# A change to a kernel

A Trainium2 kernel in raw Bass. Each change is traced through the code before it is run; then its result is given, and at the end why.

## The inputs

From the reference program:

~~~python
D_MODEL = 1024
BATCH = 1
SEQ = 256
DEPTH = 2
N_BIAS_HEADS = 8
N_BUCKETS = 32
MAX_DISTANCE = 128
Q_BLOCK = 128
NEG = -1e30
EPS = 1e-6
N_HEADS_A = 8
HEAD_DIM_A = 64
MOBA_BLOCK = 256
MOBA_TOPK = 3
LRU_WIDTH = D_MODEL // 2
LRU_BLOCKS = 8
LRU_BLOCK = LRU_WIDTH // LRU_BLOCKS
CONV_WIDTH = 4
LRU_C = 8.0
N_HEADS_C = 8
HEAD_DIM_C = D_MODEL // N_HEADS_C
N_KV_GROUPS = 2
HEADS_PER_GROUP = N_HEADS_C // N_KV_GROUPS
CMP_LEN = 32
CMP_STRIDE = 16
CMP_HIDDEN = 256
SEL_BLOCK = 64
SEL_TOPK = 16
WINDOW = 512
SEL_FORCE = 1e4
D_FF = 4 * D_MODEL
N_EVEN = (DEPTH + 1) // 2
N_ODD = DEPTH // 2
AB_IN = 3 * N_HEADS_A * HEAD_DIM_A + 2 * LRU_WIDTH
AB_OUT = N_HEADS_A * HEAD_DIM_A + LRU_WIDTH
C_KV = N_KV_GROUPS * HEAD_DIM_C
C_IN = N_HEADS_C * HEAD_DIM_C + 6 * C_KV + 3 * N_HEADS_C
C_OUT = N_HEADS_C * HEAD_DIM_C
kernel_name = 'hybrid_moba_rglru_nsa_trunk'
~~~

The reference program's inputs, by name, type and shape:

~~~text
x: float32 [1, 256, 1024]
rel_bias: float32 [32, 8]
ab_w_in: float32 [1, 1024, 2560]
ab_conv_w: float32 [1, 4, 512]
ab_conv_b: float32 [1, 512]
ab_w_rg: float32 [1, 8, 64, 64]
ab_b_rg: float32 [1, 512]
ab_w_ig: float32 [1, 8, 64, 64]
ab_b_ig: float32 [1, 512]
ab_lru_lambda: float32 [1, 512]
ab_w_out: float32 [1, 1024, 1024]
c_w_in: float32 [1, 1024, 2584]
c_cmp_pos_k: float32 [1, 32, 128]
c_cmp_pos_v: float32 [1, 32, 128]
c_cmp_k_w1: float32 [1, 4096, 256]
c_cmp_k_w2: float32 [1, 256, 128]
c_cmp_v_w1: float32 [1, 4096, 256]
c_cmp_v_w2: float32 [1, 256, 128]
c_w_out: float32 [1, 1024, 1024]
norm_mix_pre: float32 [2, 1024]
norm_mix_post: float32 [2, 1024]
norm_mlp_pre: float32 [2, 1024]
norm_mlp_post: float32 [2, 1024]
w_up: float32 [2, 1024, 4096]
w_down: float32 [2, 4096, 1024]
~~~

## The kernel

This version passes the check below. Parts that the changes do not touch are left out, as marked.

~~~python
import math
from contextlib import ExitStack
import numpy as np
import concourse.bass as bass
from concourse import mybir
F32 = mybir.dt.float32
F32R = mybir.dt.float32r
ALU = mybir.AluOpType
ACT = mybir.ActivationFunctionType
AX = mybir.AxisListType
P = 128
T = 256
TT = T // P
# ... lines 14 to 16 left out
HEADS = 8
# ... lines 18 to 22 left out
W = 512
CT = W // P
TAPS = 4
LRU_C = 8.0
DH_A = 64
DH_C = 128
GROUPS = 2
PER_GROUP = HEADS // GROUPS
CMP_LEN = 32
CMP_STRIDE = 16
NC = (T - CMP_LEN) // CMP_STRIDE + 1
CMP_HIDDEN = 256
NPAD = 32
BUCKETS = 32
# ... lines 37 to 41 left out
QS = (QS_A, QS_B, QS_C, QS_D)
# ... lines 43 to 49 left out
JOBS = 3 * HEADS
# ... lines 51 to 61 left out
def cmp_keys(i):
    return ((i + 1) * P - CMP_LEN) // CMP_STRIDE + 1
# ... lines 64 to 70 left out
KCMP_STEP, VCMP_STEP = (1 + next(s for s, units in FILL1.items() if (c, 1) in units) for c in (CMPK + 3, CMPV + 3))
def trunk(nc, x_in, w_stream, gains, lru_vec, lru_gate, rel_bias, bias_select, ident_in, gate_w,
          cmp_pos, cmp_w2, out):
    with ExitStack() as ctx:
        def sb(name, shape, dt=F32):
            return ctx.enter_context(nc.sbuf_tensor(name, shape, dt))
        def sem(name):
            return ctx.enter_context(nc.semaphore(name))
        raw = sb("raw", [P, RING, CHUNK])
        w_hi = sb("w_hi", [P, RING, CHUNK], F32R)
        w_lo = sb("w_lo", [P, RING, CHUNK], F32R)
        x = sb("x", [P, TT, D])
        tok = sb("tok", [P, TT, D])
        t_hi = sb("t_hi", [P, KT, T], F32R)
        t_lo = sb("t_lo", [P, KT, T], F32R)
        gain = sb("gain", [P, 2, D])
        toep = sb("toep", [P, HEADS, 3 * P])
        qT = sb("qT", [P, HEADS, T])
        kT = sb("kT", [P, 4, T])
        v = sb("v", [P, TT, W])
        xr = sb("xr", [P, CT, T + TAPS - 1])
        xc = tok[:, :, W:]
        decay = qT[:, CT:, :]
        def xc_tile(t):
            return xc[:, t // 2, (t % 2) * T:(t % 2 + 1) * T]
        def pairs(buf):
            return buf[:, :, :].rearrange("p (a b) t -> p a (b t)", a=2)
        rg = sb("rg", [P, CT, T])
        ig = sb("ig", [P, CT, T])
        lgate = ig[:, :, :].rearrange("p a t -> p (a t)").rearrange("p (w t n) -> p w t n", w=2, t=CT)
        mixb = sb("mixb", [P, CT, T])
        relu, square = rg[:, 0:2, :], rg[:, 2:4, :]
        cmp_in = rg
# ... lines 104 to 113 stand in the diff
        junk = sneg[:, :, :].rearrange("p a n -> p (a n)").bitcast(mybir.dt.bfloat16)[:, 0:D]
# ... lines 115 to 120 stand in the diff
        coef = sb("coef", [P, 2 * JOBS])
        stat = sb("stat", [P, 2, 4, 4 * TT])
        lvec = sb("lvec", [P, CT, 8])
        sp = sb("sp", [P, 6, CT])
        ident = sb("ident", [P, P])
        one_root = sb("one_root", [P, 1])
        table = sb("table", [BUCKETS + 1, HEADS])
        select = decay[0:BUCKETS + 1, 0:2, :].rearrange("p a t -> p (a t)")[:, 0:3 * P - 1]
        ext = mixb[0:HEADS, 0:2, :].rearrange("p a t -> p (a t)")[:, 0:3 * P - 1]
        xr_flat, ig_flat = (b[:, :, :].rearrange("p a t -> p (a t)") for b in (xr, ig))
        w2 = xr_flat[:, 2 * CMP_HIDDEN:2 * CMP_HIDDEN + 4 * P].rearrange("p (w t n) -> p w t n", w=2, t=2)
        gw = ig_flat[:, 0:KT * 3 * HEADS].rearrange("p (k n) -> p k n", k=KT)
        pos = ig_flat[:, CMP_LEN * GROUPS * NC:CMP_LEN * (GROUPS * NC + 2)].rearrange("p (w l) -> p w l", w=2)
        gw_hi = sb("gw_hi", [P, KT, 3 * HEADS], F32R)
        gw_lo = sb("gw_lo", [P, KT, 3 * HEADS], F32R)
        gates = sb("gates", [P, TT, 3 * HEADS])
        hkT = sb("hkT", [P, 2, GROUPS * NC])
        kcmp = lvec[:, :, :].rearrange("p t v -> p (t v)")[:, 0:GROUPS * NC]
        vcmp = ig_flat.rearrange("p (g n) -> p g n", g=GROUPS)
        cst = sb("cst", [P, TT, 4, HEADS])
        acc = ctx.enter_context(nc.psum_tensor("acc", [P, 4, 512], F32))
        wk = [ctx.enter_context(nc.psum_tensor(f"wk{i}", [P, 512], F32)) for i in range(4)]
        ext_dram = nc.dram_tensor("bias_rows", [HEADS, P, 3 * P - 1], F32, kind="Internal").ap()
        landed = [sem(f"landed{i}") for i in range(RING)]
        hi_ready, lo_ready = sem("hi_ready"), sem("lo_ready")
        half_done = sem("half_done")
        x_landed = [sem("x_landed0"), sem("x_landed1")]
        gain_landed = [sem("gain_post_landed"), sem("gain_pre_landed")]
        lru_landed, nsa_landed, small_landed, table_landed = (sem("lru_landed"), sem("nsa_landed"), sem("ident_landed"),
                                                              sem("table_landed"))
        ext_stored, toep_landed, out_stored = sem("ext_stored"), sem("toep_landed"), sem("out_stored")
        cleared, table_one, zeros = sem("cleared"), sem("table_one"), sem("zeros")
        ext_done, ext_read = sem("ext_done"), sem("ext_read")
        unit_done, unit_read = sem("unit_done"), sem("unit_read")
        post_sq, post_mul, post_std, x_ready = sem("post_sq"), sem("post_mul"), sem("post_std"), sem("x_ready")
        pre_std, xn_ready = sem("pre_std"), sem("xn_ready")
        xT_done, tT_hi, tT_ready = sem("xT_done"), sem("tT_hi"), sem("tT_ready")
        relu_ready, squared, h_ready = sem("relu_ready"), sem("squared"), sem("h_ready")
        sp_ready, xc_ready = sem("sp_ready"), sem("xc_ready")
        lru_gates_done, lru_gates = sem("lru_gates_done"), sem("lru_gates")
        decays, beta2_ready, beta_ready, ob_ready = sem("decays"), sem("beta2_ready"), sem("beta_ready"), sem("ob_ready")
        lru_b = sem("lru_b")
# ... lines 163 to 169 stand in the diff
        oc_ready = sem("oc_ready")
        oT_done, oT_hi, oT_ready = sem("oT_done"), sem("oT_hi"), sem("oT_ready")
        gelu_ready = sem("gelu_ready")
        act_step, dve_step = sem("act_step"), sem("dve_step")
        def unit_bank(c, half):
            return acc[:, half, :] if c - 1 in OPENS.values() else wk[half]
        def job(k):
# ... lines 177 to 179 left out
            g = head // PER_GROUP
            return head, DH_C, 0, head, GROUPS * branch + g, (GROUPS * branch + g) * DH_C
        block = ctx.enter_context(nc.Block())
        @block.sync
        def _(eng):
# ... lines 185 to 189 left out
            eng.dma_start(ident[:, :], ident_in).then_inc(small_landed, 16)
# ... lines 191 to 194 left out
            with eng.Fori(0, CHUNKS // RING - 1) as j:
                for c in range(RING):
                    eng.wait_ge(lo_ready, j * RING + (c + 1))
                    eng.dma_start(raw[:, c, :], w_stream[bass.ds(j * RING + (RING + c), 1)]
                                  .rearrange("o p f -> (o p) f")).then_inc(landed[c], 16)
            for i in range(TT):
                for half in range(2):
                    cols = slice(half * 512, (half + 1) * 512)
# ... lines 203 to 206 left out
        def _(eng):
            def load_gain(which, row):
                eng.dma_start(gain[:, which, :], bass.AP(gains.tensor, row * D, [[0, P], [1, D]]))\
                   .then_inc(gain_landed[which], 16)
# ... lines 211 to 215 left out
            eng.dma_start(lvec[:, :, :], lru_vec).then_inc(lru_landed, 16)
            eng.dma_start(lgate, lru_gate).then_inc(lru_landed, 16)
            eng.memset(xr[:, :, 0:TAPS - 1], 0.0).then_inc(cleared, 1)
            eng.wait_ge(ext_read, 1)
            eng.dma_start(ext_dram, bass.AP(ext.tensor, ext.offset, [list(ext.ap[0]), [0, P], list(ext.ap[1])]))\
               .then_inc(ext_stored, 16)
            eng.wait_ge(ext_stored, 16)
            rows = 3 * P - 1
# ... lines 224 to 238 left out
        def _(eng):
            def hi(c, load, used):
# ... lines 241 to 243 left out
                nc.scalar.activation(w_hi[:, c, :], raw[:, c, :], ACT.Copy).then_inc(hi_ready, 1)
# ... lines 245 to 248 left out
            def link(ins):
                steps[0] += 1
                ins.then_inc(act_step, 1)
                eng.wait_ge(act_step, steps[0])
            def post(b, i):
# ... lines 254 to 262 left out
                nc.scalar.activation(std, second, ACT.Sqrt, scale=1.0 / D, bias=share).then_inc(post_std, 1)
            def pre(b, i):
# ... lines 265 to 276 left out
                nc.scalar.activation(std, second, ACT.Sqrt, scale=1.0 / D, bias=share).then_inc(pre_std, 1)
            def turned(b, i):
                for half in range(2):
                    eng.wait_ge(xT_done, 2 * (TT * b + i) + half + 1)
                    nc.scalar.activation(t_hi[:, 4 * half:4 * half + 4, i * P:(i + 1) * P],
                                         wk[2 + half][:, :].rearrange("p (k t) -> p k t", k=4),
                                         ACT.Copy).then_inc(tT_hi, 1)
# ... lines 284 to 290 left out
            def evacuate(c, half):
                u = unit_of(c, half)
                src = unit_bank(c, half)[:, 0:T]
                func, scale = ACT.Copy, 1.0
# ... lines 295 to 300 left out
                elif c in (QA, QB):
                    dst, scale = qT[:, c - QA + half, :], -DH_A ** -0.5
# ... lines 303 to 306 left out
                elif c in QS:
                    dst, scale = qT[:, 2 * QS.index(c) + half, :], -DH_C ** -0.5
# ... lines 309 to 315 left out
                nc.scalar.activation(dst, src, func, scale=scale).then_inc(unit_read, 1)
            def exps(k):
                eng.wait_ge(sneg_ready, k + 1)
                if k >= 2:
                    eng.wait_ge(pT_done, k - 1)
                for i, (a, n) in enumerate(((0, P), (P, 2 * P))):
                    e = nc.scalar.activation(prob[:, k % 2, a:a + n], sneg[:, k % 2, a:a + n], ACT.Exp,
                                             scale=-1.0, bias=mneg[:, 2 * k + i:2 * k + i + 1],
                                             accum_out=sums[:, 2 * k + i:2 * k + i + 1])
                e.then_inc(exp_done, 1)
            def mlp(first, unit0):
                def relus(c, u, j4=0):
                    for s in range(2):
# ... lines 329 to 331 left out
                        nc.scalar.activation(relu[:, s, :], wk[s][:, 0:T], ACT.Relu).then_inc(unit_read, 1)
# ... lines 333 to 344 left out
            def o_parts(before, groups):
                for n, (i, half, bank) in enumerate(groups, before):
                    eng.wait_ge(oT_done, n + 1)
                    nc.scalar.activation(t_hi[:, 4 * half:4 * half + 4, i * P:(i + 1) * P],
                                         wk[bank][:, :].rearrange("p (k t) -> p k t", k=4),
                                         ACT.Copy).then_inc(oT_hi, 1)
# ... lines 351 to 360 left out
            for c in range(V0, QB):
                split(c + LEAD)
                if c == V0 + 1:
                    eng.wait_ge(sp_ready, 1)
                    nc.scalar.activation(sp[:, 1, :], sp[:, 0, :], ACT.Exp).then_inc(sp_ready, 1)
                for half in range(2):
                    evacuate(c, half)
            def lru(s):
                if s == 0:
                    eng.wait_ge(lru_gates_done, 1)
                    for w in range(2):
# ... lines 372 to 391 stand in the diff
            for k in range(JOBS0):
                for c, half in FILL0.get(k, []):
                    if half == 0:
                        split(c + LEAD)
# ... lines 396 to 400 left out
            for a in range(2):
                gated = xr[:, 2 * a:2 * a + 2, 0:T]
                nc.scalar.activation(gated, gated, ACT.Gelu_apprx_tanh).then_inc(gelu_ready, 1)
# ... lines 404 to 411 left out
                split(c + LEAD)
                for half in range(2):
                    evacuate(c, half)
            for i in range(TT):
# ... lines 416 to 422 stand in the diff
                exps(k)
                for c, half in FILL1.get(k, []):
                    if c < CMPK:
                        evacuate(c, half)
# ... lines 427 to 440 stand in the diff
                split(c + LEAD)
            boundary(3)
            mlp(MLP1, UNIT_MLP1)
            for i in range(TT):
                post(4, i)
        @block.vector
        def _(eng):
            steps = [0]
            def link(ins):
                steps[0] += 1
                ins.then_inc(dve_step, 1)
                eng.wait_ge(dve_step, steps[0])
# ... lines 453 to 459 left out
            def post(b, i):
# ... lines 461 to 465 left out
                nc.vector.tensor_tensor(tok[:, i, 512:], acc[:, 2 * i + 1, :], gain[:, 0, 512:], ALU.mult)\
                  .then_inc(post_mul, 1)
                eng.wait_ge(post_sq, k + 1)
                link(nc.vector.tensor_tensor(tok[:, i, 0:512], acc[:, 2 * i, :], gain[:, 0, 0:512], ALU.mult))
                eng.wait_ge(post_std, k + 1)
                link(nc.vector.reciprocal(std, std))
                for half in range(2):
                    cols = slice(half * 512, (half + 1) * 512)
                    nc.vector.scalar_tensor_tensor(out=x[:, i, cols], in0=tok[:, i, cols], scalar=std,
                                                   in1=x[:, i, cols], op0=ALU.mult, op1=ALU.add).then_inc(x_ready, 1)
            def pre(b, i):
# ... lines 477 to 487 left out
                nc.vector.tensor_scalar(diag[:, i, :], ident[:, :], std, None, ALU.mult).then_inc(xn_ready, 1)
            def turned(b, i):
                for half in range(2):
                    eng.wait_ge(tT_hi, 2 * (TT * b + i) + half + 1)
                    dst = slice(4 * half, 4 * half + 4), slice(i * P, (i + 1) * P)
                    nc.vector.tensor_tensor(t_lo[:, dst[0], dst[1]],
                                            wk[2 + half][:, :].rearrange("p (k t) -> p k t", k=4),
# ... lines 495 to 503 left out
            def scores(k):
# ... lines 505 to 508 left out
                for i, (a, n) in enumerate(((0, P), (P, 2 * P))):
                    s = nc.vector.tensor_tensor_reduce(
                        out=sneg[:, k % 2, a:a + n], in0=wk[2 + k % 2][:, a:a + n],
                        in1=toep[:, head, a:a + n], scale=1.0, scalar=3.0e38, op0=ALU.add, op1=ALU.min,
                        accum_out=mneg[:, 2 * k + i:2 * k + i + 1])
                s.then_inc(sneg_ready, 1)
# ... lines 515 to 519 left out
            def head_out(k):
# ... lines 521 to 525 left out
                if k >= JOBS0:
                    branch = 1 + (k - JOBS0) // HEADS
                    eng.wait_ge(gates_ready, TT)
                    link(nc.vector.tensor_tensor(c2, c2, gates[:, :, 3 * head + branch], ALU.mult))
                eng.wait_ge(pv_done, k + 1)
                for i in range(TT):
                    dst = tok[:, i, head * d:(head + 1) * d]
                    src = acc[:, 2 + k % 2, i * T:i * T + d]
                    if k < 2 * HEADS:
                        o = nc.vector.tensor_scalar(dst, src, coef[:, 2 * k + i:2 * k + i + 1], None, ALU.mult)
# ... lines 536 to 543 stand in the diff
            def pipeline(first, last, fill, extra):
                for s in range(first, last + 2):
                    if s < last:
                        scores(s)
                    if first <= s - 1 < last:
# ... lines 549 to 555 left out
            def squares(slot, s, read, sq):
# ... lines 557 to 559 left out
                nc.vector.tensor_tensor(h_hi[:, slot, :], relu[:, s, :], relu[:, s, :], ALU.mult)
                nc.vector.tensor_tensor(square[:, s, :], relu[:, s, :], relu[:, s, :], ALU.mult)\
                  .then_inc(squared, 1)
                eng.wait_ge(squared, sq + 1)
                nc.vector.tensor_tensor(h_lo[:, slot, :], square[:, s, :], h_hi[:, slot, :].bitcast(F32),
# ... lines 565 to 583 left out
            def o_parts(before, groups):
                for n, (i, half, bank) in enumerate(groups, before):
                    eng.wait_ge(oT_hi, n + 1)
                    dst = slice(4 * half, 4 * half + 4), slice(i * P, (i + 1) * P)
                    nc.vector.tensor_tensor(t_lo[:, dst[0], dst[1]],
                                            wk[bank][:, :].rearrange("p (k t) -> p k t", k=4),
# ... lines 590 to 599 left out
            for c in range(V0, QB):
                split(c + LEAD)
                if c == V0:
                    lam = lvec[:, :, 7]
                    eng.wait_ge(lru_landed, 32)
                    nc.vector.scalar_tensor_tensor(out=sp[:, 0, :], in0=lam, scalar=-1.0, in1=lam, op0=ALU.mult,
                                                   op1=ALU.min).then_inc(sp_ready, 1)
# ... lines 607 to 609 left out
                if c == XR:
                    eng.wait_ge(sp_ready, 2)
                    link(nc.vector.tensor_scalar(sp[:, 2, :], sp[:, 1, :], 2.0, None, ALU.add))
                    link(nc.vector.reciprocal(sp[:, 2, :], sp[:, 2, :]))
                    link(nc.vector.tensor_tensor(sp[:, 1, :], sp[:, 1, :], sp[:, 2, :], ALU.mult))
                    link(nc.vector.tensor_tensor(sp[:, 2, :], sp[:, 1, :], sp[:, 1, :], ALU.mult))
                    link(nc.vector.memset(sp[:, 3, :], 1.0 / 17))
                    for odd in range(15, 0, -2):
                        link(nc.vector.tensor_tensor(sp[:, 3, :], sp[:, 3, :], sp[:, 2, :], ALU.mult))
                        link(nc.vector.tensor_scalar(sp[:, 3, :], sp[:, 3, :], 1.0 / odd, None, ALU.add))
                    link(nc.vector.tensor_tensor(sp[:, 3, :], sp[:, 3, :], sp[:, 1, :], ALU.mult))
                    link(nc.vector.tensor_scalar(sp[:, 3, :], sp[:, 3, :], 2.0 * LRU_C, None, ALU.mult))
                    link(nc.vector.tensor_scalar(sp[:, 2, :], lam, -LRU_C, 0.0, ALU.mult, ALU.max))
                    link(nc.vector.tensor_tensor(sp[:, 3, :], sp[:, 3, :], sp[:, 2, :], ALU.add))
                    nc.vector.tensor_scalar(sp[:, 4, :], sp[:, 3, :], -1.0, None, ALU.mult)
# ... lines 625 to 656 stand in the diff
                tiles, feats = slice(2 * a, 2 * a + 2), slice(CT + 2 * a, CT + 2 * a + 2)
                eng.wait_ge(gelu_ready, a + 1)
                link(nc.vector.tensor_tensor(rg[:, tiles, :], xc[:, a, :].rearrange("p (b t) -> p b t", b=2),
                                             xr[:, tiles, 0:T], ALU.mult))
                link(nc.vector.tensor_copy(t_hi[:, feats, :], rg[:, tiles, :]))
                nc.vector.tensor_tensor(t_lo[:, feats, :], rg[:, tiles, :], t_hi[:, feats, :].bitcast(F32),
# ... lines 663 to 669 left out
            eng.wait_ge(nsa_landed, 48)
            link(nc.vector.tensor_copy(gw_hi[:, :, :], gw))
            nc.vector.tensor_tensor(gw_lo[:, :, :], gw, gw_hi[:, :, :].bitcast(F32), ALU.subtract)\
              .then_inc(gw_ready, 1)
            for c in range(Q1, QS_B):
# ... lines 675 to 681 stand in the diff
                    eng.wait_ge(flat_ready, 1)
                for g in range(GROUPS):
                    s = src[:, g, :]
# ... lines 685 to 717 stand in the diff
                if i == 0:
                    eng.wait_ge(cs_done, 1)
                link(nc.vector.tensor_tensor(s_i, cmp_scored[:, i, :, 0:n], cmp_bias[i], ALU.add))
                link(nc.vector.tensor_reduce(cst[:, i, 0, :], s_i, AX.X, ALU.min))
                m = cst[:, i, 0, :]
                nc.vector.tensor_tensor(s_i, s_i, bass.AP(m.tensor, m.offset, [list(m.ap[0]), [1, HEADS], [0, n]]),
                                        ALU.subtract).then_inc(cs_ready, 1)
            def cmp_probs(i):
                e_i = ce[:, i, :, 0:cmp_keys(i)]
                eng.wait_ge(ce_exp, i + 1)
                nc.vector.scalar_tensor_tensor(out=e_i, in0=cmp_bias[i], scalar=MASKED / 10, in1=e_i,
                                               op0=ALU.is_lt, op1=ALU.mult).then_inc(ce_ready, 1)
                eng.wait_ge(ce_ready, i + 1)
                link(nc.vector.tensor_reduce(cst[:, i, 1, :], e_i, AX.X, ALU.add))
                link(nc.vector.tensor_scalar(cst[:, i, 1, :], cst[:, i, 1, :], 1e-30, None, ALU.max))
                link(nc.vector.reciprocal(cst[:, i, 2, :], cst[:, i, 1, :]))
# ... lines 734 to 740 stand in the diff
                    o = nc.vector.scalar_tensor_tensor(out=dst, in0=wk[2 * i + g][:, j * P:(j + 1) * P],
                                                       scalar=cst[:, i, 3, h:h + 1], in1=dst,
                                                       op0=ALU.mult, op1=ALU.add)
                o.then_inc(oc_ready, 1)
            cmp_scored = wk[0][:, 0:T].rearrange("p (i h n) -> p i h n", i=TT, h=HEADS)
            cmp_bias = [toep[:, :, CMP_LEN - 1:P:CMP_STRIDE], toep[:, :, P + CMP_LEN - 1::CMP_STRIDE]]
            flattened = next(s for s, units in FILL1.items() if (VC, 1) in units)
            def extra(s):
                units = FILL1.get(s, [])
                for which in range(2):
# ... lines 751 to 778 stand in the diff
            boundary(3)
            mlp(MLP1, UNIT_MLP1)
            for i in range(TT):
                post(4, i)
        @block.tensor
        def _(eng):
            PASSES = ((0, 0), (1, 0), (0, 1))
            t_part, w_part, h_part = (t_hi, t_lo), (w_hi, w_lo), (h_hi, h_lo)
            def group(psum, lhsT, rhs, n, before=lambda k: None):
                for k in range(n):
                    before(k)
                    for a, w in PASSES:
                        m = nc.tensor.matmul(psum, lhsT(k, a, w), rhs(k, a, w), start=k == 0 and (a, w) == (0, 0),
                                             stop=k == n - 1 and (a, w) == PASSES[-1])
# ... lines 793 to 795 left out
            def up_unit(slot, half, bank, before=lambda k: None):
                return group(wk[bank][:, 0:T],
# ... lines 798 to 809 left out
            def products(i, slot, r0, part, first=False, last=False):
                for half in range(2):
                    for r in range(2):
                        for a, w in PASSES:
                            m = nc.tensor.matmul(
# ... lines 815 to 818 left out
                                stop=last and r == 1 and (a, w) == PASSES[-1])
# ... lines 820 to 866 left out
            def transposed_o(groups, ready):
                for i, half, bank in groups:
                    ready(i)
                    for q in range(4):
                        k = 4 * half + q
                        m = nc.tensor.transpose(wk[bank][:, q * P:(q + 1) * P], tok[:, i, k * P:(k + 1) * P],
                                                ident[:, :])
                    m.then_inc(oT_done, 1)
            def scores(k):
                head, d, p0, qs, ks, v0 = job(k)
                eng.wait_ge(unit_read, unit_of(last_chunk(k), 1) + 1)
                if k >= 2:
                    eng.wait_ge(sneg_ready, k - 1)
                bank = wk[2 + k % 2]
                q, kk = qT[p0:p0 + d, qs, :], kT[p0:p0 + d, ks, :]
                nc.tensor.matmul(bank[:, 0:P], q[:, 0:P], kk[:, 0:P], start=True, stop=True)
                nc.tensor.matmul(bank[:, P:3 * P], q[:, P:T], kk, start=True, stop=True).then_inc(scores_done, 1)
            def turn(k):
# ... lines 885 to 887 left out
                for n in range(3):
                    m = nc.tensor.transpose(acc[:, k % 2, n * P:(n + 1) * P], prob[:, k % 2, n * P:(n + 1) * P],
                                            ident[:, :])
                m.then_inc(pT_done, 1)
            def values(k):
                head, d, p0, qs, ks, v0 = job(k)
                eng.wait_ge(pT_ready, k + 1)
                if k >= 2:
                    eng.wait_ge(o_ready, k - 1)
# ... lines 897 to 899 left out
                nc.tensor.matmul(bank[:, T:T + d], pt[:, P:2 * P], v[:, 0, v0:v0 + d], start=True, stop=False)
                nc.tensor.matmul(bank[:, T:T + d], pt[:, 2 * P:3 * P], v[:, 1, v0:v0 + d], start=False, stop=True)\
# ... lines 902 to 913 left out
            def cmp_unit(c, half):
                if c < CMPK:
                    return unit(c, half)
                which, at = divmod(c - CMPK, 4)
                if half == 0:
                    eng.wait_ge(lo_ready, c + 1)
                if at == 0 and half == 0:
                    eng.wait_ge(flat_ready, which + 1)
# ... lines 922 to 940 stand in the diff
                if which == 0:
                    for t in range(2):
                        m = nc.tensor.matmul(wk[0][:, P:P + GROUPS * NC], w2[:, 0, t, :], hkT[:, t, :],
                                             start=t == 0, stop=t == 1)
                else:
                    for g in range(GROUPS):
                        for t in range(2):
                            m = nc.tensor.matmul(wk[1][:, T + g * P:T + (g + 1) * P],
                                                 hvT[:, t, g, :, :].rearrange("p j n -> p (j n)"),
                                                 w2[:, 1, t, :], start=t == 0, stop=t == 1)
                m.then_inc(kv_done, 1)
# ... lines 952 to 974 left out
            eng.wait_ge(small_landed, 16)
            opening(0)
            eng.wait_ge(table_landed, 32)
            nc.tensor.matmul(acc[0:HEADS, 3, 0:3 * P - 1], table[:, :], select, start=True, stop=True)\
# ... lines 979 to 985 stand in the diff
                    m = nc.tensor.matmul(acc[:, t, w * T:(w + 1) * T], lgate[:, w, t, :], xc_tile(t),
                                         start=True, stop=True)
            m.then_inc(lru_gates_done, 1)
            def extra0(s):
                if s == 0:
                    eng.wait_ge(lru_gates, 8)
            pipeline(0, JOBS0, FILL0, unit, extra0)
            transposed_o(((0, 0, 2), (1, 0, 3)), lambda i: eng.wait_ge(o_ready, JOBS0))
            eng.wait_ge(ob_ready, 1)
            out_chunk(OUT0, CT, True)
            eng.wait_ge(ob_ready, 2)
            out_chunk(OUT0 + 1, CT + 2, False)
# ... lines 998 to 1000 left out
            keep_clock(12, ident[:, :])
# ... lines 1002 to 1007 left out
            for i in range(TT):
                group(wk[2 + i][:, 0:3 * HEADS], lambda k, a, w: t_part[a][:, k, i * P:(i + 1) * P],
                      lambda k, a, w: (gw_hi, gw_lo)[w][:, k, :], KT).then_inc(gates_done, 1)
            eng.wait_ge(gates_ready, TT)
            def extra(s):
                if s == KCMP_STEP:
                    hidden_turned(0)
                if s == KCMP_STEP + 1:
                    compressed(0)
                if s == KCMP_STEP + 2:
                    eng.wait_ge(kv_ready, 1)
                    for i in range(TT):
                        for h in range(HEADS):
                            g, at = h // PER_GROUP, (i * HEADS + h) * 16
# ... lines 1022 to 1031 stand in the diff
                            at = (i * GROUPS + g) * P
# ... lines 1033 to 1048 stand in the diff
            eng.wait_ge(lo_ready, OUT1 + 1)
            products(0, OUT1 % RING, 0, t_part, True).then_inc(half_done, 1)
            eng.wait_ge(oT_ready, 6)
            products(1, OUT1 % RING, 0, t_part, True).then_inc(half_done, 1)
            out_chunk(OUT1 + 1, 2, False)
            closing(OUT1 + 2, (4, 6), t_part)
            turned(3, 0)
            keep_clock(12, ident[:, :])
            turned(3, 1)
            mlp(3, MLP1, UNIT_MLP1)
def bucket_rows():
    exact = BUCKETS // 2
    rows = np.zeros((BUCKETS + 1, 3 * P - 1), np.float32)
    for j in range(3 * P - 1):
        n = T - 1 - j
        if n < 0:
            rows[BUCKETS, j] = MASKED
        elif n < exact:
            rows[n, j] = -1.0
        else:
            large = exact + int(math.log(n / exact) / math.log(128 / exact) * (BUCKETS - exact))
            rows[min(large, BUCKETS - 1), j] = -1.0
    return rows
# ... lines 1072 to 1074 left out
def rows(w):
    return w.reshape(-1, 2, P, D).transpose(0, 2, 1, 3).reshape(-1, P, 2 * D)
def places(w):
    return w.reshape(-1, 8, P, CMP_HIDDEN).transpose(0, 2, 1, 3).reshape(-1, P, CHUNK)
def kernel(**inputs):
# ... lines 1080 to 1085 left out
    def mlp_stream(layer):
        up, down = columns(a["w_up"][layer]), rows(a["w_down"][layer])
# ... lines 1088 to 1091 left out
    def q_part(j):
        return columns(c_in[:, j * GROUPS * DH_C:(j + 1) * GROUPS * DH_C])
# ... lines 1094 to 1129 left out
~~~

## The check

Each version is built for the chip and then run in the instruction-level simulator with its race detector on. The run must end, and the outputs must be finite and agree with the reference within bounds. A version can fail by a data race, a semaphore race, a deadlock, NaN or inf, wrong values, a read of memory that it has not written, or a refusal by the build. The simulator fills memory that was never written with NaN and refuses most reads of bytes that still belong to an earlier tile.

## Change 1, to the kernel above

~~~diff
--- before.py
+++ after.py
@@ -104,10 +104,9 @@
         hidden = xr[:, :, :].rearrange("p a t -> p (a t)")[:, 0:2 * CMP_HIDDEN].rearrange("p (w n) -> p w n", w=2)
         hvT = mixb[:, 0:2, :].rearrange("p t (g j n) -> p t g j n", g=GROUPS, j=PER_GROUP)
         ce = mixb[:, 2:4, :].rearrange("p i (h n) -> p i h n", h=HEADS)
-        flat_hi = sb("flat_hi", [P, 2, CMP_LEN * GROUPS * NC], F32R)
-        flat_lo = sb("flat_lo", [P, 2, CMP_LEN * GROUPS * NC], F32R)
-        h_hi, h_lo = (f[:, :, :].rearrange("p w n -> p (w n)")[:, 0:4 * T].rearrange("p (s t) -> p s t", s=4)
-                      for f in (flat_hi, flat_lo))
+        flat = sb("flat", [P, 2, CMP_LEN, 2, GROUPS * NC], F32R)
+        h_flat = flat[:, :, :, :, :].rearrange("p w l a n -> p (w l a n)")[:, 0:8 * T]
+        h_hi, h_lo = (h_flat[:, n * 4 * T:(n + 1) * 4 * T].rearrange("p (s t) -> p s t", s=4) for n in range(2))
         sneg = sb("sneg", [P, 2, 3 * P])
         prob = sb("prob", [P, 2, 3 * P])
         diag = prob[:, :, 0:P]
@@ -115,6 +114,7 @@
         pT = sb("pT", [P, 2, 3 * P])
         rg_flat = rg[:, :, :].rearrange("p a t -> p (a t)")
         cs = rg_flat[:, 0:T].rearrange("p (i h n) -> p i h n", i=TT, h=HEADS)
+        halves_sum = rg_flat[0:2 * GROUPS * NC, 3 * T:3 * T + GROUPS * NC]
         cpT = rg_flat[:, T:3 * T].rearrange("p (i g t) -> p i g t", i=TT, g=GROUPS)
         mneg = sb("mneg", [P, 2 * JOBS])
         sums = sb("sums", [P, 2 * JOBS])
@@ -163,7 +163,7 @@
         scores_done, sneg_ready, exp_done = sem("scores_done"), sem("sneg_ready"), sem("exp_done")
         pT_done, pT_ready, pv_done, o_ready = sem("pT_done"), sem("pT_ready"), sem("pv_done"), sem("o_ready")
         gw_ready, gates_done, gates_ready = sem("gw_ready"), sem("gates_done"), sem("gates_ready")
-        flat_ready, cmp_gelu = sem("flat_ready"), sem("cmp_gelu")
+        flat_ready, cmp_product = sem("flat_ready"), sem("cmp_product")
         hT_done, hT_ready, kv_done, kv_ready = sem("hT_done"), sem("hT_ready"), sem("kv_done"), sem("kv_ready")
         cs_done, cs_ready, ce_exp, ce_ready = sem("cs_done"), sem("cs_ready"), sem("ce_exp"), sem("ce_ready")
         cpT_done, cpT_ready, cpv_done = sem("cpT_done"), sem("cpT_ready"), sem("cpv_done")
@@ -372,20 +372,20 @@
                         for t in range(CT):
                             nc.scalar.activation((rg, ig)[w][:, t, :], acc[:, t, w * T:(w + 1) * T],
                                                  ACT.Sigmoid, bias=lvec[:, t, 5 + w:6 + w]).then_inc(lru_gates, 1)
-                if s == 1:
-                    eng.wait_ge(lru_gates, 8)
-                    eng.wait_ge(sp_ready, 3)
-                    eng.wait_ge(ext_stored, 16)
-                    for w in range(2):
-                        for t in range(CT):
-                            nc.scalar.activation((decay, mixb)[w][:, t, :], rg[:, t, :], ACT.Exp,
-                                                 scale=sp[:, 4 + w, t:t + 1]).then_inc(decays, 1)
-                if s == 2:
+                if s in (1, 2):
+                    if s == 1:
+                        eng.wait_ge(lru_gates, 8)
+                        eng.wait_ge(sp_ready, 3)
+                        eng.wait_ge(ext_stored, 16)
+                    for t in range(CT):
+                        nc.scalar.activation((decay, mixb)[s - 1][:, t, :], rg[:, t, :], ACT.Exp,
+                                             scale=sp[:, 3 + s, t:t + 1]).then_inc(decays, 1)
+                if s == 3:
                     eng.wait_ge(decays, 2 * CT)
                     for t in range(CT):
                         nc.scalar.activation(rg[:, t, :], rg[:, t, :], ACT.Tanh, scale=sp[:, 3, t:t + 1])\
                           .then_inc(decays, 1)
-                if s == 3:
+                if s == 4:
                     eng.wait_ge(beta2_ready, 1)
                     nc.scalar.activation(mixb[:, :, :], mixb[:, :, :], ACT.Sqrt).then_inc(beta_ready, 1)
             lru(0)
@@ -416,7 +416,24 @@
                 eng.wait_ge(gates_done, i + 1)
                 nc.scalar.activation(gates[:, i, :], wk[2 + i][:, 0:3 * HEADS], ACT.Sigmoid)\
                   .then_inc(gates_ready, 1)
+            def cmp_hidden(which):
+                eng.wait_ge(hT_done, which + 1)
+                for t in range(2):
+                    src = wk[which][:, t * NPAD:t * NPAD + GROUPS * NC]
+                    if which == 0:
+                        o = nc.scalar.activation(hkT[:, t, :], src, ACT.Gelu_apprx_tanh)
+                    else:
+                        s4 = bass.AP(src.tensor, src.offset,
+                                     [list(src.ap[0]), [NC, GROUPS], [0, PER_GROUP], [1, NC]])
+                        o = nc.scalar.activation(hvT[:, t, :, :, 0:NC], s4, ACT.Gelu_apprx_tanh)
+                o.then_inc(hT_ready, 1)
             for k in range(JOBS0, JOBS):
+                if k == KCMP_STEP + 3:
+                    for i in range(TT):
+                        n = cmp_keys(i)
+                        eng.wait_ge(cs_ready, i + 1)
+                        nc.scalar.activation(ce[:, i, :, 0:n], cs[:, i, :, 0:n], ACT.Exp, scale=-1.0)\
+                          .then_inc(ce_exp, 1)
                 for c, half in FILL1.get(k, []):
                     if half == 0:
                         split(c + LEAD)
@@ -427,14 +444,18 @@
                     elif half == 1 and c in (CMPK + 3, CMPV + 3):
                         which = (c - CMPK) // 4
                         eng.wait_ge(half_done, 2 * c + 2)
-                        nc.scalar.activation(hidden[0:GROUPS * NC, which, :], wk[which][0:GROUPS * NC, 0:CMP_HIDDEN],
-                                             ACT.Gelu_apprx_tanh).then_inc(cmp_gelu, 1)
-                if k == KCMP_STEP + 3:
-                    for i in range(TT):
-                        n = cmp_keys(i)
-                        eng.wait_ge(cs_ready, i + 1)
-                        nc.scalar.activation(ce[:, i, :, 0:n], cs[:, i, :, 0:n], ACT.Exp, scale=-1.0)\
-                          .then_inc(ce_exp, 1)
+                        nc.scalar.activation(hidden[0:2 * GROUPS * NC, which, :],
+                                             wk[which][0:2 * GROUPS * NC, 0:CMP_HIDDEN], ACT.Copy)\
+                          .then_inc(cmp_product, 1)
+                if k == KCMP_STEP:
+                    cmp_hidden(0)
+            cmp_hidden(1)
+            eng.wait_ge(kv_done, 2)
+            for j in range(PER_GROUP):
+                rows = slice(j * NPAD, (j + 1) * NPAD)
+                nc.scalar.activation(vcmp[rows, :, j * P:(j + 1) * P],
+                                     wk[1][rows, T:2 * T].rearrange("p (g d) -> p g d", g=GROUPS), ACT.Copy)\
+                  .then_inc(kv_ready, 1)
             load_sqrt()
             o_parts(2, [(i, half, 2 * i + half) for i in range(TT) for half in range(2)])
             for c in range(OUT1, MLP1):
@@ -536,8 +557,6 @@
                     else:
                         if i == 0:
                             eng.wait_ge(o_ready, k - HEADS + 1)
-                        if i == 0 and k == JOBS - 1:
-                            eng.wait_ge(oc_ready, 1)
                         o = nc.vector.scalar_tensor_tensor(out=dst, in0=src, scalar=coef[:, 2 * k + i:2 * k + i + 1],
                                                            in1=dst, op0=ALU.mult, op1=ALU.add)
                 o.then_inc(o_ready, 1)
@@ -625,32 +644,35 @@
                     nc.vector.tensor_scalar(sp[:, 5, :], sp[:, 3, :], -2.0, None, ALU.mult).then_inc(sp_ready, 1)
                 if c == QA:
                     eng.wait_ge(unit_read, unit_of(XR + 1, 1) + 1)
-                    for t in range(CT):
-                        link(nc.vector.tensor_scalar(xc_tile(t), xr[:, t, 0:T], lvec[:, t, 0:1],
-                                                     lvec[:, t, 4:5], ALU.mult, ALU.add))
-                        for tap in range(1, TAPS):
-                            o = nc.vector.scalar_tensor_tensor(out=xc_tile(t), in0=xr[:, t, tap:tap + T],
-                                                               scalar=lvec[:, t, tap:tap + 1], in1=xc_tile(t),
-                                                               op0=ALU.mult, op1=ALU.add)
-                            if tap < TAPS - 1:
-                                link(o)
-                        o.then_inc(xc_ready, 1)
+                    for tap in range(TAPS):
+                        for t in range(CT):
+                            if tap == 0:
+                                o = nc.vector.tensor_scalar(xc_tile(t), xr[:, t, 0:T], lvec[:, t, 0:1],
+                                                            lvec[:, t, 4:5], ALU.mult, ALU.add)
+                            else:
+                                o = nc.vector.scalar_tensor_tensor(out=xc_tile(t), in0=xr[:, t, tap:tap + T],
+                                                                   scalar=lvec[:, t, tap:tap + 1], in1=xc_tile(t),
+                                                                   op0=ALU.mult, op1=ALU.add)
+                        if tap < TAPS - 1:
+                            link(o)
+                    o.then_inc(xc_ready, 1)
             def recurrence(s):
                 if s == 1:
                     eng.wait_ge(lru_gates, 8)
                     link(nc.vector.tensor_tensor(pairs(ig), pairs(ig), xc, ALU.mult))
-                elif s == 2:
+                elif s == 3:
                     eng.wait_ge(decays, 3 * CT)
                     nc.vector.scalar_tensor_tensor(out=mixb[:, :, :], in0=mixb[:, :, :], scalar=1.0,
                                                    in1=rg[:, :, :], op0=ALU.add, op1=ALU.mult)\
                       .then_inc(beta2_ready, 1)
-                elif s == 3:
+                elif s == 4:
                     eng.wait_ge(beta_ready, 1)
                     link(nc.vector.tensor_tensor(ig[:, :, :], ig[:, :, :], mixb[:, :, :], ALU.mult))
-                elif 4 <= s < 4 + CT:
-                    t = s - 4
-                    link(nc.vector.tensor_tensor_scan(xc_tile(t), decay[:, t, :], ig[:, t, :], 0.0,
-                                                      ALU.mult, ALU.add))
+                elif 5 <= s < 5 + CT // 2:
+                    for t in (2 * (s - 5), 2 * (s - 5) + 1):
+                        o = nc.vector.tensor_tensor_scan(xc_tile(t), decay[:, t, :], ig[:, t, :], 0.0,
+                                                         ALU.mult, ALU.add)
+                    link(o)
             eng.wait_ge(toep_landed, 32)
             pipeline(0, JOBS0, FILL0, recurrence)
             for a in range(2):
@@ -675,7 +697,7 @@
                 split(c + LEAD)
             def flatten(which):
                 src = cmp_in[:, 2 * which:2 * which + 2, :]
-                flat = ig[:, :, :].rearrange("p a t -> p (a t)")[:, 0:CMP_LEN * GROUPS * NC]\
+                blocks_f32 = ig[:, :, :].rearrange("p a t -> p (a t)")[:, 0:CMP_LEN * GROUPS * NC]\
                     .rearrange("p (l g n) -> p l g n", l=CMP_LEN, g=GROUPS)
                 eng.wait_ge(unit_read, unit_of((KC, VC)[which], 1) + 1)
                 if which == 1:
@@ -685,33 +707,12 @@
                     blocks = bass.AP(s.tensor, s.offset, [list(s.ap[0]), [1, CMP_LEN], [CMP_STRIDE, NC]])
                     p = pos[:, which, :]
                     emb = bass.AP(p.tensor, p.offset, [list(p.ap[0]), [1, CMP_LEN], [0, NC]])
-                    o = nc.vector.tensor_tensor(flat[:, :, g, :], blocks, emb, ALU.add)
+                    o = nc.vector.tensor_tensor(blocks_f32[:, :, g, :], blocks, emb, ALU.add)
                 link(o)
-                flat1 = flat.rearrange("p l g n -> p (l g n)")
-                link(nc.vector.tensor_copy(flat_hi[:, which, :], flat1))
-                nc.vector.tensor_tensor(flat_lo[:, which, :], flat1, flat_hi[:, which, :].bitcast(F32),
+                flat1 = blocks_f32.rearrange("p l g n -> p l (g n)")
+                link(nc.vector.tensor_copy(flat[:, which, :, 0, :], flat1))
+                nc.vector.tensor_tensor(flat[:, which, :, 1, :], flat1, flat[:, which, :, 0, :].bitcast(F32),
                                         ALU.subtract).then_inc(flat_ready, 1)
-            def cmp_hidden(which):
-                eng.wait_ge(hT_done, which + 1)
-                for t in range(2):
-                    src = wk[which][:, t * NPAD:t * NPAD + GROUPS * NC]
-                    if which == 0:
-                        o = nc.vector.tensor_copy(hkT[:, t, :], src)
-                    else:
-                        s4 = bass.AP(src.tensor, src.offset,
-                                     [list(src.ap[0]), [NC, GROUPS], [0, PER_GROUP], [1, NC]])
-                        o = nc.vector.tensor_copy(hvT[:, t, :, :, 0:NC], s4)
-                o.then_inc(hT_ready, 1)
-            def cmp_kv(which):
-                eng.wait_ge(kv_done, which + 1)
-                if which == 0:
-                    nc.vector.tensor_copy(kcmp[:, :], wk[0][:, P:P + GROUPS * NC]).then_inc(kv_ready, 1)
-                else:
-                    for j in range(PER_GROUP):
-                        rows = slice(j * NPAD, (j + 1) * NPAD)
-                        o = nc.vector.tensor_copy(vcmp[rows, :, j * P:(j + 1) * P],
-                                                  wk[1][rows, T:2 * T].rearrange("p (g d) -> p g d", g=GROUPS))
-                    o.then_inc(kv_ready, 1)
             def cmp_scores(i):
                 n = cmp_keys(i)
                 s_i = cs[:, i, :, 0:n]
@@ -734,7 +735,7 @@
                 link(nc.vector.tensor_tensor(cst[:, i, 3, :], cst[:, i, 2, :], gates[:, i, 0::3], ALU.mult))
             def cmp_out(i):
                 eng.wait_ge(cpv_done, i + 1)
-                eng.wait_ge(o_ready, JOBS - 1 + i)
+                eng.wait_ge(o_ready, JOBS)
                 for h in range(HEADS):
                     g, j = divmod(h, PER_GROUP)
                     dst = tok[:, i, h * P:(h + 1) * P]
@@ -751,28 +752,26 @@
                     if ((KC, VC)[which], 1) in units:
                         flatten(which)
                 if s == flattened + 1:
+                    n = GROUPS * NC
+                    nc.vector.tensor_tensor(halves_sum, ident[0:2 * n, 0:n], ident[0:2 * n, n:2 * n], ALU.add)
                     link(nc.vector.memset(ig[:, :, :], 0.0))
-                if s == KCMP_STEP:
-                    cmp_hidden(0)
                 if s == KCMP_STEP + 1:
-                    cmp_kv(0)
+                    eng.wait_ge(kv_done, 1)
+                    nc.vector.tensor_copy(kcmp[:, :], wk[0][:, P:P + GROUPS * NC]).then_inc(kv_ready, 1)
                 if s == KCMP_STEP + 2:
                     for i in range(TT):
                         cmp_scores(i)
-                if s == KCMP_STEP + 4:
+                if s == KCMP_STEP + 3:
                     for i in range(TT):
                         cmp_probs(i)
-                if s == VCMP_STEP:
-                    cmp_hidden(1)
-                if s == VCMP_STEP + 1:
-                    cmp_kv(1)
+                if s == KCMP_STEP + 4:
                     eng.wait_ge(cpT_done, 1)
                     nc.vector.tensor_copy(cpT, wk[0][:, :].rearrange("p (i g t) -> p i g t", i=TT, g=GROUPS))\
                       .then_inc(cpT_ready, 1)
-                if s >= JOBS:
-                    cmp_out(s - JOBS)
             link(nc.vector.memset(mixb[:, :, :], 0.0))
             pipeline(JOBS0, JOBS, FILL1, extra)
+            for i in range(TT):
+                cmp_out(i)
             o_parts(2, [(i, half, 2 * i + half) for i in range(TT) for half in range(2)])
             for c in range(OUT1, MLP1):
                 split(c + LEAD)
@@ -922,19 +921,18 @@
                     eng.wait_ge(unit_read, unit_of(KW, 1) + 1)
                 for q in range(4):
                     place = 8 * at + 4 * half + q
-                    for a, w in PASSES:
-                        m = nc.tensor.matmul(wk[which][0:GROUPS * NC, 0:CMP_HIDDEN],
-                                             (flat_hi, flat_lo)[a][:, which, place * GROUPS * NC:(place + 1) * GROUPS * NC],
+                    for w in range(2):
+                        m = nc.tensor.matmul(wk[which][0:2 * GROUPS * NC, 0:CMP_HIDDEN],
+                                             flat[:, which, place, :, :].rearrange("p a n -> p (a n)"),
                                              weights(c % RING, w)[:, 4 * half + q, :],
-                                             start=place == 0 and (a, w) == (0, 0),
-                                             stop=place == CMP_LEN - 1 and (a, w) == PASSES[-1])
+                                             start=(place, w) == (0, 0), stop=(place, w) == (CMP_LEN - 1, 1))
                 m.then_inc(half_done, 1)
             def hidden_turned(which):
-                eng.wait_ge(cmp_gelu, which + 1)
+                eng.wait_ge(cmp_product, which + 1)
                 for t in range(2):
-                    m = nc.tensor.transpose(wk[which][:, t * NPAD:t * NPAD + GROUPS * NC],
-                                            hidden[0:GROUPS * NC, which, t * P:(t + 1) * P],
-                                            ident[0:GROUPS * NC, 0:GROUPS * NC])
+                    m = nc.tensor.matmul(wk[which][:, t * NPAD:t * NPAD + GROUPS * NC],
+                                         hidden[0:2 * GROUPS * NC, which, t * P:(t + 1) * P], halves_sum,
+                                         start=True, stop=True)
                 m.then_inc(hT_done, 1)
             def compressed(which):
                 eng.wait_ge(hT_ready, which + 1)
@@ -979,7 +977,7 @@
               .then_inc(ext_done, 1)
             for c in range(XR, QB):
                 chunk(c)
-            eng.wait_ge(xc_ready, CT)
+            eng.wait_ge(xc_ready, 1)
             eng.wait_ge(lru_landed, 32)
             for t in range(CT):
                 for w in range(2):
@@ -1022,10 +1020,7 @@
                             m = nc.tensor.matmul(wk[0][:, at:at + NC], qT[:, h, i * P:(i + 1) * P],
                                                  kcmp[:, g * NC:(g + 1) * NC], start=True, stop=True)
                     m.then_inc(cs_done, 1)
-                if s == VCMP_STEP:
-                    hidden_turned(1)
-                if s == VCMP_STEP + 1:
-                    compressed(1)
+                if s == KCMP_STEP + 4:
                     eng.wait_ge(ce_ready, TT)
                     for i in range(TT):
                         for g in range(GROUPS):
@@ -1033,16 +1028,18 @@
                             m = nc.tensor.transpose(wk[0][:, at:at + P], ce[:, i, g * PER_GROUP:(g + 1) * PER_GROUP, :]
                                                     .rearrange("p h n -> p (h n)"), ident[:, :])
                     m.then_inc(cpT_done, 1)
+                if s == VCMP_STEP:
+                    hidden_turned(1)
                 if s == JOBS:
-                    eng.wait_ge(kv_ready, 2)
-                    eng.wait_ge(cpT_ready, 1)
-                    eng.wait_ge(sneg_ready, JOBS)
-                    for i in range(TT):
-                        for g in range(GROUPS):
-                            m = nc.tensor.matmul(wk[2 * i + g][:, :], cpT[:, i, g, :], vcmp[:, g, :],
-                                                 start=True, stop=True)
-                        m.then_inc(cpv_done, 1)
+                    compressed(1)
             pipeline(JOBS0, JOBS, FILL1, cmp_unit, extra)
+            eng.wait_ge(kv_ready, 1 + PER_GROUP)
+            eng.wait_ge(cpT_ready, 1)
+            eng.wait_ge(sneg_ready, JOBS)
+            for i in range(TT):
+                for g in range(GROUPS):
+                    m = nc.tensor.matmul(wk[2 * i + g][:, :], cpT[:, i, g, :], vcmp[:, g, :], start=True, stop=True)
+                m.then_inc(cpv_done, 1)
             transposed_o(((0, 0, 0), (0, 1, 1)), lambda i: eng.wait_ge(o_ready, JOBS))
             transposed_o(((1, 0, 2), (1, 1, 3)), lambda i: eng.wait_ge(oc_ready, TT))
             eng.wait_ge(oT_ready, 4)
~~~

### Trace

1. Hunks in order.
- `flat_hi`/`flat_lo` become one `flat` [P,2,32,2,30]; `h_hi`/`h_lo` alias its first 2048 columns.
- `halves_sum` is added at `rg_flat[0:60, 768:798]`.
- Semaphore `cmp_gelu` becomes `cmp_product`.
- ACT `lru`: decays are split over s=1,2, tanh moves to 3, sqrt to 4.
- ACT gains `cmp_hidden`, the `vcmp` copies (`kv_ready` +4) and an earlier `ce` exp; `hidden` becomes a Copy of 60 rows.
- DVE `head_out` loses `wait_ge(oc_ready, 1)` at k = JOBS-1.
- DVE conv loops go tap-major with one `xc_ready`; the recurrence is shifted and its scans paired.
- `flatten` writes interleaved halves; DVE `cmp_hidden`/`cmp_kv` go.
- `cmp_out` waits `o_ready` >= JOBS for both i and runs after the pipeline; extras are rescheduled.
- PE: two passes with 60 stationary columns; `hidden_turned` is a matmul; `xc_ready` wait is 1; cpT transposes move to KCMP_STEP+4, `compressed(1)` to s == JOBS, cpv matmuls after the pipeline.

2. Sizes. NC = (256-32)/16+1 = 15, so GROUPS*NC = 30. Old buffers: 2 × 2×960×4 = 15360 B per partition. New: 2×32×2×30×4 = 15360 B. Nothing grows. `h_flat` takes 2048 of 3840 columns. `h_lo` now covers columns 1024 to 2047, reaching the first 128 columns of which=1. The product matmuls precede the last MLP on PE's in-order queue, and the first MLP's reads precede KC's units, whose `unit_read` is awaited by `flatten`.

3. Does the two-pass product keep the value? Rows 0:30 of `wk[which]` collect hi·w_hi + hi·w_lo; rows 30:60 collect lo·w_hi + lo·w_lo. Start is only at (0,0), stop only at (31,1). `halves_sum = ident[0:60,0:30] + ident[0:60,30:60]`, so row r is one in column r mod 30. `hidden.T @ halves_sum` is [128,30] and sums both halves. GELU then follows the sum. It is the former result plus the small lo·lo term.

4. Is `halves_sum` ordered and intact? Its bytes lie in VC's rg tile 3, last read by `flatten(1)` at s = flattened, which ends in linked ops. The write comes at flattened+1 on DVE. `cmp_product` is raised on ACT after `exps(KCMP_STEP-1)`, which waited `sneg_ready` for that job. DVE is strict FIFO, so this covers the write if at least three steps separate VC from KCMP_STEP. Four CMPK chunks of two units lie between, but FILL1 is not printed. `cs` uses 0:256 and `cpT` 256:768, so neither overwrites it before `hidden_turned(1)`.

5. ACT `cmp_hidden(0)` waits `hT_done` >= 1 at the end of step KCMP_STEP. PE raises it in extra(KCMP_STEP), needing `cmp_product` 1 from the previous ACT step. PE's `compressed(0)` waits `hT_ready` 1. No printed wait makes PE depend on later ACT work. `s4` is [15,2],[0,4],[1,15] against hvT [2,4,15]; the shapes match, and ScalarE may read PSUM.

6. `kv_ready`: DVE adds 1 after `kv_done` >= 1; ACT adds four after `kv_done` >= 2. `kv_done` 2 comes from `compressed(1)` at s == JOBS, after PE's own wait `kv_ready` >= 1 at KCMP_STEP+2. So ACT cannot satisfy that wait. The final wait of 1+4 = 5 needs every increment.

7. Exp and cpT moves. ACT at KCMP_STEP+3 waits `cs_ready` 1, 2 from DVE's extra(KCMP_STEP+2), which needs `cs_done` from PE's same step. DVE at +3 waits `ce_exp` 1, 2. PE at +4 waits `ce_ready` 2, which follows DVE's read of scores in wk[0], so the transposes into wk[0] are ordered. CMPV's products meanwhile use wk[1]. No cycle appears.

8. LRU and conv. Tap-major: tap 0 for t = 0..3, then link on t = 3; DVE's FIFO makes that completion cover the earlier three. After tap 3, one `xc_ready` matches PE's wait of 1. ACT s=1 uses sp[4] into decay, s=2 uses sp[5] into mixb, both before tanh overwrites rg under `decays` >= 8. DVE at s=3 waits 12; scans at s=5 do t=0,1 and at s=6 do t=2,3. These counts close.

9. What did the removed `wait_ge(oc_ready, 1)` carry? Before: `cmp_out(0)` waited `o_ready` >= JOBS-1 and raised `oc_ready` to 1; `head_out(JOBS-1)` waited for that, then raised `o_ready` to JOBS. So `o_ready` >= JOBS implied `cmp_out(0)` was finished. Now `head_out(JOBS-1)` raises `o_ready` to JOBS with no `cmp_out` done, and `cmp_out(0)` itself waits `o_ready` >= JOBS.

10. Who relied on it? PE's unchanged line: `transposed_o(((0, 0, 0), (0, 1, 1)), lambda i: eng.wait_ge(o_ready, JOBS))`. Run it after the cpv matmuls. For i=0 cpv fills wk[0], wk[1] and raises `cpv_done` to 1; i=1 fills wk[2], wk[3] and raises it to 2. PE then needs `o_ready` = JOBS and starts transposes: read `tok[:, 0, k*128:...]`, write wk[0], then wk[1]. DVE, released by the same value, runs `cmp_out(0)`: eight ops reading `wk[2*0+g][:, j*P:(j+1)*P]` (wk[0], wk[1]) and updating `tok[:, 0, h*128:...]`.

11. Does any other wait stand between? `transposed_o` contains only `ready(i)`; the `oc_ready` >= TT wait belongs to the second call, for i=1, after those transposes issue. `kv_ready`, `cpT_ready` and `sneg_ready` JOBS all concern earlier work. PE raises nothing later that `cmp_out(0)` awaits. So PE writes wk[0] while DVE reads it, and reads tok[:,0] while DVE writes it, with no order. The Trainium skill's PSUM page says TensorE write and VectorE read of one bank × quadrant together raise a collision, so PSUM must be guarded by semaphore; tok is unordered too. The i=1 pair is still ordered by `oc_ready` >= 2.

12. Weighing. Sizes, operand rules and semaphore counts close; one spacing rests on unprinted FILL1. The missing order between `cmp_out(0)` and the first `transposed_o` exists on every schedule. Wrong values would be its consequence, but the detector should meet unordered access on wk[0] or tok first. Forecast: data race.

Verdict before the run: it fails with a data race (chance of passing: 4 in 100).

### Result

The version failed with a data race.

~~~text
PsumBankConflict: PSUM bank conflict (core 0): DVE READ(wk0) and the earlier PE WRITE(wk0) both use PSUM bank 4, partitions 0-31, and nothing orders them: the earlier instruction is PE instruction #2713 and engine DVE is only synchronized with PE instructions through #2707.
Prior Instruction I-4235 :  PE Matmult out=[dt.float32@wk0_set+384:[[512, 128], [1, 128]]] in=[dt.float32@ident_set:[[128, 128], [1, 128]], dt.float32@tok_set+384:[[2048, 128], [1, 128]]] start_tensor_calc=True stop_tensor_calc=True is_transpose=True tile_size=(128, 128) tile_position=(0, 0)  update:S[oT_done]++1
Current Instruction I-1723 : DVE TensorScalarPtr wait:S[o_ready]>=24 out=[dt.float32@tok_set:[[2048, 128], [1, 128]]] in=[dt.float32@wk0_set:[[512, 128], [1, 128]], dt.float32@cst_set+24:[[64, 128], [1, 1]], dt.float32@tok_set:[[2048, 128], [1, 128]]] op0=AluOpType.mult reverse0=False op1=AluOpType.add reverse1=False apply_transpose=False is_tensor_scalar_addr=False is_scalar_tensor_tensor=True is_tensor_tensor_scan=False negate_second_output=False 
~~~

## Trying a fix

Steps 9 to 11 found it. PE #2713 is the `+384` transpose into `wk0`; DVE's read, waiting `o_ready` >= 24, is `cmp_out(0)`, synchronized only through #2707. The first `transposed_o` must wait for `oc_ready` 1; restoring the `head_out` wait would deadlock against `cmp_out`.

~~~diff
--- before.py
+++ after.py
@@ -1041,5 +1041,5 @@
                     m = nc.tensor.matmul(wk[2 * i + g][:, :], cpT[:, i, g, :], vcmp[:, g, :], start=True, stop=True)
                 m.then_inc(cpv_done, 1)
-            transposed_o(((0, 0, 0), (0, 1, 1)), lambda i: eng.wait_ge(o_ready, JOBS))
+            transposed_o(((0, 0, 0), (0, 1, 1)), lambda i: eng.wait_ge(oc_ready, 1))
             transposed_o(((1, 0, 2), (1, 1, 3)), lambda i: eng.wait_ge(oc_ready, TT))
             eng.wait_ge(oT_ready, 4)
~~~

`oc_ready` 1 comes from the last op of `cmp_out(0)`, after its reads of wk[0] and wk[1] and its updates of tok[:, 0]. That op itself follows `o_ready` JOBS. `cmp_out(0)` needs only cpv products issued earlier on PE, so no cycle arises; the second increment follows the first on DVE. A later fault in the left-out output code could still show, but the run had already reached the end of the attention part. Chance of passing: 92 in 100.

The patched version passed the check.

The run confirms that `oc_ready` 1 removes the reported conflict; the patched version was not run on a chip. The patch cures the fault and gives up only the overlap of the first `transposed_o` with `cmp_out(0)`, which was the race. The other hunks passed with it, and none was tested alone.

## Why change 1 failed

The Trainium skill's PSUM page gives the rule: a TensorE write and a VectorE read of one bank and quadrant need a semaphore between them. Before the change, `head_out(JOBS - 1)` waited for `cmp_out(0)` before it raised `o_ready` to `JOBS`, which protected `wk` and `tok` alike. A run on a chip could go wrong too: the page reports wrong data from colliding reads, and an unordered transpose could take `tok` before the compressed branch is added.

The trace in hindsight. Steps 9 to 11 decided it. Step 4 is false in one detail: `flatten` does not end in linked ops, since its last subtract raises `flat_ready` without a link; its last read of `rg` is linked, so the argument stands. Step 4 also rested on the unprinted `FILL1`, and step 2 placed the first MLP before the KC units without printed lines. The patched version differs from the failing one in one wait, so in the simulator its pass settles the doubts about `halves_sum`, the `h_lo` alias, the two-pass product and the semaphore counts. The message reports a conflict on `wk0` alone, so the race on `tok` is read from the code. Wrong values from the race were not observed, because the check stopped at the conflict.

To carry over. When a wait is removed, or an instruction is moved past an increment that others wait for, list every wait that relied on the old order transitively. Here PE's wait on `o_ready` covered `cmp_out(0)` only because `cmp_out(0)` came before `head_out(JOBS - 1)` on DVE, which the deleted `oc_ready` wait required and the move after the pipeline reversed.
